# A change to a kernel

A Trainium2 kernel in raw Bass. Each change is traced through the code before it is run; then its result is given, and at the end why.

## The inputs

From the reference program:

~~~python
D_MODEL = 1024
BATCH = 1
SEQ = 512
DEPTH = 2
DEC_BATCH = 8
DEC_SEQ = 4
PAST_LEN = 2048
PAGE_SIZE = 128
SSM_GROUP = 16
N_GROUPS = D_MODEL // SSM_GROUP
SSM_STATE = 64
HEAD_DIM = 64
N_HEADS = D_MODEL // HEAD_DIM
N_KV_HEADS = 4
Q_PER_KV = N_HEADS // N_KV_HEADS
WINDOW = 128
NUM_BUCKETS = 32
MAX_DISTANCE = 128
D_FF = ((8 * D_MODEL // 3 + 127) // 128) * 128
CONV_WIDTH = 3
PLE_DIM = 256
N_A_LAYERS = DEPTH // 2
N_B_LAYERS = DEPTH - N_A_LAYERS
EPS = 1e-6
kernel_name = 'yoco_s5_swa_sink_convffn_step'
~~~

The reference program's inputs, by name, type and shape:

~~~text
x_prompt: float32 [1, 512, 1024]
x_sample: float32 [8, 4, 1024]
state_ssm_re: float32 [1, 8, 64, 64]
state_ssm_im: float32 [1, 8, 64, 64]
state_ffn_conv: float32 [2, 8, 2, 5632]
cache_k_win: float32 [8, 128, 4, 64]
cache_v_win: float32 [8, 128, 4, 64]
p_prompt: float32 [2, 1, 512, 256]
p_sample: float32 [2, 8, 4, 256]
g_mix: float32 [2, 1024]
g_ffn: float32 [2, 1024]
g_ple: float32 [2, 1024]
ssm_lam_re: float32 [1, 64, 64]
ssm_lam_im: float32 [1, 64, 64]
ssm_log_dt: float32 [1, 64]
ssm_b_re: float32 [1, 64, 64, 16]
ssm_b_im: float32 [1, 64, 64, 16]
ssm_c_re: float32 [1, 64, 16, 64]
ssm_c_im: float32 [1, 64, 16, 64]
ssm_d: float32 [1, 1024]
w_glu: float32 [1, 1024, 2048]
b_glu: float32 [1, 2048]
g_kv: float32 [1024]
w_k: float32 [1024, 256]
w_v: float32 [1024, 256]
k_norm: float32 [64]
w_q: float32 [1, 1024, 1024]
q_norm: float32 [1, 64]
sinks: float32 [1, 16]
w_o: float32 [1, 1024, 1024]
rel_bias: float32 [32, 16]
w_up: float32 [2, 1024, 5632]
conv_w: float32 [2, 3, 5632]
conv_b: float32 [2, 5632]
w_down: float32 [2, 2816, 1024]
w_ple_in: float32 [2, 256, 1024]
w_ple_gate: float32 [2, 1024, 1024]
~~~

## The kernel

This version passes the check below. Parts that the changes do not touch are left out, as marked.

~~~python
import math
from contextlib import ExitStack
import numpy as np
import concourse.bass as bass
from concourse import mybir
F32 = mybir.dt.float32
F32R = mybir.dt.float32r
I32 = mybir.dt.int32
ALU = mybir.AluOpType
ACT = mybir.ActivationFunctionType
AX_X = mybir.AxisListType.X
P = 128
D = 1024
KC = D // P
SEQ = 512
NSEQ = 8
STEPS = 4
NTOK = SEQ + NSEQ * STEPS
# ... lines 19 to 21 left out
CH = 8
NB = SEQ // CH
NU_ = NB + NSEQ
NC_ = NB + 2 * NSEQ
NBL = D // 16
PAIRS = 32
FQ = 4
CG = 16
FF = 2816
FC = FF // P
# ... lines 32 to 53 left out
V_GMIX, V_GFFN, V_GPLE, V_GKV, V_D, V_BGLU, V_KN, V_QN, V_N = 0, 16, 32, 48, 56, 64, 80, 81, 82
def constants():
# ... lines 56 to 75 left out
    for row in range(P):
        c[row, C_MSK + row % CG] = 1.0
# ... lines 78 to 80 left out
class Chain:
    def __init__(self, eng, sem):
        self.eng, self.sem, self.base, self.k, self.i, self.per = eng, sem, 0, 0, None, 0
# ... lines 84 to 86 left out
        at = self.base + self.k
# ... lines 88 to 91 left out
    def leave(self, turns):
        assert self.k == self.per, (self.k, self.per)
        self.base += turns * self.per
        self.k, self.i = 0, None
def build(nc, x_prompt, x_sample, state_ssm_re, state_ssm_im, state_ffn_conv, cache_k_win, cache_v_win,
# ... lines 97 to 101 left out
    with ExitStack() as ctx:
# ... lines 103 to 127 left out
        def sem(name):
            name, _ = shared(name)
            if name not in sems:
                sems[name] = ctx.enter_context(nc.semaphore(name))
            return sems[name]
# ... lines 133 to 136 left out
        ctx.enter_context(nc.sbuf_tensor("arena", [P, room // 4 - 8], F32))
        class Region:
            def __init__(self, at):
                self.at = at
            def __call__(self, name, shape, dt=F32):
                t = nc.alloc_sbuf_tensor_at(name, shape, dt, offset=self.at)
                self.at += (int(np.prod(shape[1:])) * 4 + 31) // 32 * 32
                assert self.at <= base + room - 32, (name, self.at - base - room)
# ... lines 145 to 153 left out
        spl_at = perm.at
        SPL = perm("SPL", [P, 2, 2, SLOT, P], F32R)
        wk_at = perm.at
# ... lines 157 to 161 left out
        VEC = perm("VEC", [P, V_N])
        CP = perm("CP", [P, 2, 4, FC * 2])
# ... lines 164 to 171 left out
        PC = nc.alloc_sbuf_tensor_at("PC", [P, PAIRS, 2, CH, CG], F32, offset=n_at)
        early = Region(n_at + 2 * PAIRS * CH * CG * 4)
        TAB = early("TAB", [P, 2, 1024])
        KKE = early("KKE", [P, KC // 2, 2 * CH - 1, CG])
        SSQ = early("SSQ", [P, CH])
        RST = early("RST", [P, CH])
        MSK = early("MSK", [P, CG])
        DG = early("DG", [P, KC, CG])
        DGV = early("DGV", [P, KC])
        assert early.at <= spl_at
# ... lines 182 to 188 stand in the diff
        assert scr.at <= wk_at
        DEC = nc.alloc_sbuf_tensor_at("DEC", [P, PAIRS, NB], F32, offset=wk_at)
        TV = nc.alloc_sbuf_tensor_at("TV", [P, 2, NSEQ, PAIRS], F32, offset=wk_at)
        Z = nc.alloc_sbuf_tensor_at("Z", [P, KC, 2, NTOK], F32R, offset=perm.at)
        XS = nc.alloc_sbuf_tensor_at("XS", [P, CH, D], F32, offset=perm.at)
        KT = [nc.alloc_sbuf_tensor_at("KT%d" % h, [P, KC // 2, 8, CH * CG], F32, offset=o) for h, o in
              ((0, perm.at + KC * NTOK * 4), (1, n_at))]
        BD = nc.alloc_sbuf_tensor_at("BD", [P, 2, PAIRS, 2 * CG], F32, offset=perm.at + KC * NTOK * 4 - 8192)
        BN = nc.alloc_sbuf_tensor_at("BN", [PAIRS, 2, P, CG], F32, offset=n_at)
        ph1 = Region(perm.at + 2 * KC * NTOK * 4)
        uz_at = ph1.at
        UZ = ph1("UZ", [P, NBL, NC_])
        ca_at = ph1.at
        CA = ph1("CA", [P, 2, PAIRS, CH + 1, CG])
        PR = ph1("PR", [P, PR_ROWS, PAIRS])
        h0_at = ph1.at
        H0 = ph1("H0", [P, 2, NSEQ, PAIRS])
        VSM = ph1("VSM", [P, 2, NSEQ, PAIRS])
        FS = ph1("FS", [P, 2, PAIRS])
        hsv_at = ph1.at
        HSV = ph1("HSV", [P, 2, 2, FQ, NU_ + 1])
        ZTK = ph1("ZTK", [P, CH, P])
        CN = nc.alloc_sbuf_tensor_at("CN", [PAIRS, 2, 2, CG, 64], F32, offset=ca_at)
        BC = nc.alloc_sbuf_tensor_at("BC", [P, 2, PAIRS, CG], F32, offset=hsv_at)
        FSO = nc.alloc_sbuf_tensor_at("FSO", [PAIRS, 2, P], F32, offset=h0_at + 2 * NSEQ * PAIRS * 4)
        VSO = nc.alloc_sbuf_tensor_at("VSO", [P, 2, 2, P], F32, offset=h0_at)
        stg = Region(uz_at)
        LAMS = stg("LAMS", [64, P])
        VECS = stg("VECS", [V_N, P])
        CPS = stg("CPS", [88, 4, P])
        STS = stg("STS", [P, 2, 2, P])
        LD2 = stg("LD2", [2, PAIRS])
        SEL = stg("SEL", [2, P])
        G2 = stg("G2", [2, PAIRS * CG])
        GS = stg("GS", [P, PAIRS * CG])
        SQJ = stg("SQJ", [P, D])
        assert stg.at <= uz_at + NBL * NC_ * 4
# ... lines 226 to 237 left out
        YS = yst("YS", [P, 4, D])
        YSS = yst("YSS", [32, D])
# ... lines 240 to 245 left out
        at = Region(perm.at)
# ... lines 247 to 270 left out
        assert ug.at <= nl_at + KC * NTOK * 4
        PB0 = nc.alloc_sbuf_tensor_at("PB0", [P, 4, 256], F32, offset=perm.at + (2 * KC - 2) * NTOK * 4)
        ACC = ctx.enter_context(nc.psum_tensor("ACC", [P, 4, 512], F32))
        SS = ctx.enter_context(nc.psum_tensor("SS", [P, 2, 512], F32))
        MI = ctx.enter_context(nc.psum_tensor("MI", [P, 2, 512], F32))
        ZB = (MI[:], ACC[:, 2:4, :])
        ZH, ZL = Z[:, :, 0, :], Z[:, :, 1, :]
        PA = SS[:, 0, 256:512].rearrange("p (j q) -> p j q", q=PAIRS)
        EA = ACC[:, 2:4, :].rearrange("p b n -> p (b n)")
        XB = (MI[:, 0], MI[:, 1], ACC[:, 0], ACC[:, 1])
        XG = [(h, NBL // 2 * h + b, min(6, NBL // 2 - b)) for h in range(2) for b in range(0, NBL // 2, 6)]
        ROW = (2 * CH - 1) * CG
        TAPS = ROW * (KC // 2)
        kernel_rows = [bias_rows.rearrange("h a n -> (h a n)")[P * TAPS * h:P * TAPS * (h + 1)].rearrange(
            "(b c n) -> c b n", c=CG, n=TAPS) for h in range(2)]
        def by_chunk(row):
            return row.rearrange("p (h t) -> p h t", h=2)[:, :, 0:HP].rearrange("p h (c i) -> p h c i", i=CH)
        def by_sample(row):
            return row.rearrange("p (h t) -> p h t", h=2)[:, :, HP:HT].rearrange("p h (b t) -> p h b t", t=STEPS)
        def acc(u):
            return ACC[:, 2 * u:2 * u + 2, 0:HT]
        def halves(row):
            return row.rearrange("p (h t) -> p h t", h=2)
        UPB = ((ACC[:, 0:2, :], ACC[:, 2:4, :]), (SS[:, 0:2, :], MI[:, 0:2, :]))
# ... lines 295 to 307 left out
        def window(h0, h1, t0, rows, cols):
            at0 = 127 - t0
            v = flat[h0:h1, at0:at0 + rows * (BW - 1)].rearrange("h (t s) -> h t s", s=BW - 1)
            return v[:, :, 0:cols]
# ... lines 312 to 319 left out
        def head_rows(a):
            return slice(HD * a, HD * a + HD)
        def block_at(n):
            return HT * (n // 2) + P * (n % 2)
        def outputs_of(g, S2):
            if units[g] is None:
                return [((slice(4 * p2, 4 * p2 + 4), slice(HT * h + HP, HT * h + HT)),
# ... lines 327 to 329 left out
            return [((slice(4 * p2 + r0, 4 * p2 + r0 + 2), slice(block_at(n), block_at(n) + P)),
# ... lines 331 to 338 left out
        def _(sp):
            LOAD = [sem("load0"), sem("load1")]
            with nc.allow_non_contiguous_dma(reason="64 small elements"):
# ... lines 342 to 346 left out
                sp.dma_start(G2[:].rearrange("a (q c) -> a q c", c=CG),
                             g_mix[0].rearrange("(q a c) -> a q c", a=2, c=CG)).then_inc(sem("g_in"), 16)
            for r, src in enumerate((ssm_b_re, ssm_b_im)):
                sp.dma_start(BN[:, r], src[0].rearrange("(q a) s c -> q (a s) c", a=2)).then_inc(sem("b_in"), 16)
            sp.wait_ge(sem("x_pair2"), 16)
            for r, src in enumerate((ssm_c_re, ssm_c_im)):
                sp.dma_start(CN[:, r].rearrange("q a c s -> q (a c s)"),
                             src[0].rearrange("(q a) c s -> q (a c s)", a=2)).then_inc(sem("c_in"), 16)
            with nc.allow_non_contiguous_dma(reason="64 small elements"):
                sp.dma_start(MSK[:], consts[:, C_MSK:C_MSK + CG]).then_inc(sem("mask_in"), 16)
            for at0, src in ((V_GMIX, g_mix), (V_GFFN, g_ffn), (V_GPLE, g_ple)):
                sp.dma_start(VECS[at0:at0 + 16, :], src.rearrange("l (c p) -> (l c) p", p=P)).then_inc(sem("vec_in"), 16)
# ... lines 359 to 364 left out
            for r, src in enumerate((state_ssm_re, state_ssm_im)):
# ... lines 366 to 375 left out
            def stream(name, parts, begin=0):
# ... lines 377 to 384 left out
                if name == "glu":
                    for h in range(2):
# ... lines 387 to 389 left out
                        sp.wait_ge(sem("uz_made"), len(XG))
                        if h:
                            sp.wait_ge(sem("v_made"), KC // 2)
                        sp.wait_ge(sem("kk_out"), 16 * h + 16)
                        for f in range(KC // 2):
                            for j in range(CH):
                                at0 = ROW * f + CG * (CH - 1 - j)
                                sp.dma_start(KT[h][CG * j:CG * j + CG, f],
                                             kernel_rows[h][:, :, at0:at0 + CG * CH]).then_inc(sem("kt_in%d" % (KC // 2 * h + f)), 16)
                    sp.wait_ge(sem("kt_in%d" % (KC - 1)), 16 * CH)
                    turn(0, False)
                    with sp.Fori(1, n) as i:
                        turn(i, True)
                else:
                    with sp.Fori(begin, n) as i:
                        turn(i, True)
            def up_parts(l):
                return lambda i, u: [(RAW[:, u, 0:KC, :], columns(w_up[l], i * P + FF * u))]
            def down_parts(l):
                return lambda i, u: [(RAW[:, u, 0:SLOT, :],
# ... lines 410 to 413 left out
            stream("glu", lambda i, u: [(RAW[:, u, 0:KC, :], columns(w_glu[0], (i + 1) * P + (D * (1 - u) - P)))])
# ... lines 415 to 452 left out
        def _(pool):
            chain = Chain(pool, sem("pool_chain"))
            LOAD = [sem("load0"), sem("load1")]
            PIN = nc.gpsimd
            PIN.memset(XS[64:NC_, 0:CH // 2, :], 0.0).then_inc(sem("xz_set"), 1)
            pool.wait_ge(sem("xz_set"), 1)
            chain.link(PIN.memset(ONES[:], 1.0))
            chain.link(PIN.memset(EPSB[:], EPS))
            chain.link(PIN.memset(BONES[0:64, 64:128], 0.0))
            chain.link(PIN.memset(BONES[64:128, 0:64], 0.0))
            chain.link(PIN.memset(BONES[0:64, 0:64], 1.0))
            chain.link(PIN.memset(BONES[64:128, 64:128], 1.0))
            PIN.memset(TIC[:], 0.0).then_inc(sem("ones_set"), 1)
            pool.wait_ge(sem("ones_set"), 1)
            PIN.memset(KKE[:, :, 0:CH - 1, :], 0.0).then_inc(sem("kz_set"), 1)
            pool.wait_ge(sem("kz_set"), 1)
            def powers(h):
                pairs = slice(PAIRS // 2 * h, PAIRS // 2 * h + PAIRS // 2)
                for at0, n, to, row in ((0, 1, 1, A_RE), (0, 2, 2, A2_RE), (0, 4, 4, A4_RE), (4, 1, 8, A4_RE)):
                    tab = [TAB[:, k, 0:PAIRS // 2 * n * CG].rearrange("p (q c) -> p q c", c=n * CG) for k in range(2)]
                    for o in range(2):
                        for k in range(2):
                            last = PIN.tensor_tensor(tab[k], CA[:, o ^ k, pairs, at0:at0 + n, :].rearrange("p q t c -> p q (t c)"),
                                                     PR[:, row + k, pairs].unsqueeze(2).to_broadcast([P, PAIRS // 2, n * CG]), ALU.mult)
# ... lines 477 to 486 stand in the diff
                w = A4_RE + 2 if lv == 0 else t - 3
                PIN.tensor_tensor(PR[:, X4:X4 + 2, :], PR[:, w:w + 2, :], PR[:, w:w + 2, :], ALU.mult)
                chain.link(PIN.tensor_tensor(PR[:, X6, :], PR[:, w, :], PR[:, w + 1, :], ALU.mult))
                PIN.tensor_tensor(PR[:, t, :], PR[:, X4, :], PR[:, X5, :], ALU.subtract)
                PIN.tensor_tensor(PR[:, t + 2, :], PR[:, X4, :], PR[:, X5, :], ALU.subtract)
                last = PIN.tensor_tensor(PR[:, t + 1, :], PR[:, X6, :], PR[:, X6, :], ALU.add)
                if lv < 5:
                    chain.link(last)
            last.then_inc(sem("turns_ready"), 1)
# ... lines 496 to 506 stand in the diff
                n = i * 2 + strip_of(name, u)
                hi, lo = SPL[:, u, 0, 0:kt, :], SPL[:, u, 1, 0:kt, :]
                pool.wait_ge(LOAD[u], (n - u) * 32 + 64)
                if count:
                    pool.wait_ge(sem("strip_done"), n - 1)
                PIN.tensor_tensor(TIC[:], EPSB[:], EPSB[:], ALU.add)
                PIN.tensor_scalar(hi, RAW[:, u, 0:kt, :], 1.0, 1.0, ALU.mult, ALU.mult).then_inc(sem("high_done"), 1)
                pool.wait_ge(sem("high_done"), n + 1)
                PIN.tensor_tensor(lo, RAW[:, u, 0:kt, :], hi.bitcast(F32), ALU.subtract).then_inc(sem("split_done"), 1)
            def sample_queries():
                pool.wait_ge(sem("strip_done"), first["wo"])
                PIN.memset(QM[:], 0.0).then_inc(sem("qm_zero"), 1)
                pool.wait_ge(sem("qm_zero"), 1)
                pool.wait_ge(sem("head_done"), KC + 2)
                for p2 in range(2):
                    for h in range(2):
                        src = QN[:, 4 * p2:4 * p2 + 4, HT * h + HP:HT * h + HT].rearrange("p r (b t) -> p b r t", t=STEPS)
                        PIN.tensor_scalar(QC[:, p2, 64 * h:64 * h + 64].rearrange("p (b r t) -> p b r t", b=4, r=RQ), src,
                                          1.0, 1.0, ALU.mult, ALU.mult)
                        flat_q = QM[:, p2].rearrange("p b n -> p (b n)")
                        for b in range(4):
                            at0 = (P + 16) * (4 * h + b)
                            last = PIN.tensor_scalar(flat_q[:, at0:at0 + 16].rearrange("p (r t) -> p r t", r=RQ), src[:, b],
                                                     1.0, 1.0, ALU.mult, ALU.mult)
                last.then_inc(sem("smp_placed"), 1)
            def scale(g):
                w0, w = span(g)
                pool.wait_ge(sem("att_recip"), g + 1)
                for j in range(4):
                    last = PIN.tensor_scalar(probs(g)[:, j, w0:w], probs(g)[:, j, w0:w], SM[:, g % 3, 5, j:j + 1], 1.0,
                                             ALU.mult, ALU.mult)
                last.then_inc(sem("att_probs"), 1)
            for name, n in order:
# ... lines 540 to 543 left out
                if name == "wo":
                    split(name, 0, 0, kt, True)
                    for g in range(NU):
                        scale(g)
# ... lines 548 to 554 left out
        def _(pe):
# ... lines 556 to 566 left out
            for r in range(2):
                for c in range(CG):
                    last = tr(ACC[:, 2 + r, PAIRS * c:PAIRS * c + PAIRS], BN[:, r, :, c], IDN[0:PAIRS, 0:PAIRS])
            last.then_inc(sem("b_made"), 1)
            pe.wait_ge(sem("c_in"), 32)
            for r in range(2):
                for c in range(CG):
                    for a in range(2):
                        last = mm(ACC[64 * a:64 * a + 64, r, PAIRS * c:PAIRS * c + PAIRS], CN[:, r, a, c, :],
# ... lines 576 to 582 left out
            for m in range(KC):
                for jh in range(2):
# ... lines 585 to 588 left out
                    for j in range(4):
                        last = turn(XB[2 * (m % 2) + jh][:, NC_ * j:NC_ * j + NC_], XS[0:NC_, 4 * jh + j, P * m:P * m + P], NC_)
                    last.then_inc(sem("x_made"), 1)
            pe.wait_ge(sem("vec_in"), 160)
            pe.wait_ge(sem("x_turned"), 2 * KC)
            turn(ACC[:, 0, 0:V_N], VECS[:], V_N).then_inc(sem("vec_made"), 1)
            pe.wait_ge(sem("cp_in"), 128)
            for t in range(4):
                last = turn(ACC[:, 1, 88 * t:88 * t + 88], CPS[:, t, :], 88)
            last.then_inc(sem("cp_made"), 1)
            pe.wait_ge(sem("st_in"), 64)
            pe.wait_ge(sem("x_turned"), 2 * KC)
            for r in range(2):
                for h in range(2):
                    last = turn(MI[:, r, P * h:P * h + P], STS[:, r, h, :], P)
            last.then_inc(sem("st_made"), 1)
            pe.wait_ge(sem("h0_done"), 2)
            for g, (h, b0, n) in enumerate(XG):
                pe.wait_ge(sem("x_scaled"), CH * (h + 1))
                if g >= 2:
# ... lines 609 to 615 stand in the diff
                for h in range(2):
                    last = mm(SS[:, h, 0:HT], ONES[:], SQS[:, HT * h:HT * h + HT], start=True, stop=True)
                last.then_inc(sem(name + "_total"), 1)
            def turn_b(f):
                pe.wait_ge(sem("pc_ready"), f // 4 + 1)
                pe.wait_ge(sem("uz_done"), len(XG))
                for x in range(2):
                    if f:
                        pe.wait_ge(sem("bt_done"), 2 * f + x - 1)
                    for q in range(2):
                        for r in range(2):
                            at0 = P * (2 * q + r)
                            last = turn(MI[:, x, at0:at0 + P], PC[:, FQ * f + 2 * x + q, r].rearrange("p j c -> p (j c)"), P)
# ... lines 629 to 635 stand in the diff
                        for r in range(2):
                            pair = PAIRS // 2 * h + FQ * f + q
                            mm(out[32 * q:32 * q + 32, P * f:P * f + P], BD[:, r, pair, :],
                               CA[:, r, pair, 0:CH, :].rearrange("p t c -> p (t c)"), start=r == 0, stop=False,
                               skip_group_check=True)
                    last = mm(out[:, P * f:P * f + CG], IDN[:], DG[:, KC // 2 * h + f, :], start=False, stop=True,
                              skip_group_check=True)
                last.then_inc(sem("kk_made"), 1)
            def inputs(f):
                pe.wait_ge(sem("bt_done"), 2 * f + 2)
                if f:
                    pe.wait_ge(sem("v_taken"), f)
                    pe.wait_ge(sem("vsm_done"), f)
                else:
                    pe.wait_ge(sem("vec_done"), 2)
                for q in range(FQ):
                    for r in range(2):
                        for a in range(2):
                            rows = slice(64 * a, 64 * a + 64)
                            last = mm(ACC[rows, r, NU_ * q:NU_ * q + NU_],
                                      PC[:, FQ * f + q, r].rearrange("p j c -> p (j c)")[:, rows],
                                      UZ[:, 8 * f + 2 * q + a, NSEQ:NC_], start=True, stop=True, skip_group_check=True)
                last.then_inc(sem("v_made"), 1)
            def outputs(f):
                par = f % 2
                pe.wait_ge(sem("kt_in%d" % f), 16 * CH)
                if f:
                    pe.wait_ge(sem("y_taken"), f)
                else:
                    pe.wait_ge(sem("kk_taken"), 1)
                for q in range(FQ):
                    for a in range(2):
                        mm(SS[0:NU_, a, P * q:P * q + P], UZ[:, 8 * f + 2 * q + a, 0:NU_], KT[f // 4][:, f % 4, 2 * q + a, :],
# ... lines 669 to 674 stand in the diff
                            rows = slice(64 * a, 64 * a + 64)
                            last = mm(SS[0:NU_, a, P * q:P * q + P], HSV[rows, par, r, q, 0:NU_],
                                      CA[rows, r, FQ * f + q, 1:CH + 1, :].rearrange("p t c -> p (t c)"),
                                      start=False, stop=r == 1, skip_group_check=True)
                last.then_inc(sem("y_made"), 1)
            def turn_z(f):
                pe.wait_ge(sem("y_taken"), f + 1)
                if f >= 2:
                    pe.wait_ge(sem("z_split"), f - 1)
                if f == 1:
                    pe.wait_ge(sem("kk_taken"), 2)
                for i in range(CH):
                    last = turn(ZB[f % 2][:, i // 4, NU_ * (i % 4):NU_ * (i % 4) + NU_], ZTK[0:NU_, i, :], NU_)
                last.then_inc(sem("z_turned"), 1)
            turn_b(0)
            turn_b(1)
# ... lines 691 to 704 stand in the diff
                    if ready:
                        pe.wait_ge(sem(ready), k0 + k + 1 + before(ready))
                    for n, (w, x) in enumerate(((0, xh), (0, xl), (1, xh))):
                        for h in range(2):
                            last = mm(out[:, h, :], SPL[:, u, w, w0 + k, :], x[:, k0 + k, HT * h:HT * h + HT],
                                      start=start and k == 0 and n == 0, stop=stop and k == kt - 1 and n == 2)
                return last
# ... lines 712 to 812 left out
            def ple(l):
# ... lines 814 to 828 left out
                def half_product(out, kt, w0, xh, xl, h):
                    for k in range(kt):
                        for n, (w, x) in enumerate(((0, xh), (0, xl), (1, xh))):
# ... lines 832 to 851 left out
                if l == 1:
# ... lines 853 to 863 left out
                    for m in range(KC - 1):
                        last = turn(ACC[0:32, m // 4, P * (m % 4):P * (m % 4) + P], HSMP[:, m, :], P)
# ... lines 866 to 875 left out
                    turn(ACC[0:32, m // 4, P * (m % 4):P * (m % 4) + P], HSMP[:, m, :], P).then_inc(sem("smp_turned"), 1)
# ... lines 877 to 933 left out
            S = ACC[:].rearrange("p (g a) (b n) -> p g (a b) n", g=2, b=2)
# ... lines 935 to 1043 left out
        def _(act):
            chain = Chain(act, sem("act_chain"))
            A = nc.scalar.activation
            def copy(out, in_, **kw):
                return A(out, in_, ACT.Copy, **kw)
# ... lines 1049 to 1056 left out
            def high_square(name, m, g0, dst, first=False):
# ... lines 1058 to 1060 left out
                gain = VEC[:, g0 + m:g0 + m + 1] if isinstance(m, int) else VEC[:, bass.ds(m + g0, 1)]
                A(dst[:, m, :], H[:, m, :], ACT.Copy, scale=gain).then_inc(sem(name + "_high"), 1)
                A(SQ, H[:, m, :], ACT.Square).then_inc(sem(name + "_sq"), 1)
            def root(name):
# ... lines 1065 to 1068 left out
                A(halves(RSTD[:]), SS[:, :, 0:HT], ACT.Sqrt, bias=EPSB[:], scale=1.0 / D).then_inc(sem(name + "_root"), 1)
            def high(name, of, g0, dst):
                with act.Fori(0, KC) as i:
                    act.wait_ge(sem(of + "_h"), i + 1 + before(of + "_h"))
                    A(dst[:, i, :], H[:, i, :], ACT.Copy, scale=VEC[:, bass.ds(i + g0, 1)]).then_inc(sem(name + "_high"), 1)
            chunks = x_prompt[0].rearrange("(c j) d -> c j d", j=CH)
            act.wait_ge(sem("lam_in"), 48)
            act.dma_start(XS[0:NSEQ, 0:STEPS, :], x_sample).then_inc(sem("x_in"), 16)
            act.dma_start(XS[NU_:NC_, STEPS:CH, :], x_sample).then_inc(sem("x_in"), 16)
            act.wait_ge(sem("xz_set"), 1)
            for i in range(4):
                act.dma_start(XS[NSEQ:NU_, 2 * i:2 * i + 2, :], chunks[:, 2 * i:2 * i + 2, :]).then_inc(sem("x_pair%d" % i), 16)
# ... lines 1081 to 1084 left out
            for j in range(CH):
# ... lines 1086 to 1089 left out
                junk = SQJ[0:NC_, :] if j % 2 else ZTK[0:NC_].rearrange("p i c -> p (i c)")
                A(junk, XS[0:NC_, j, :], ACT.Square, accum_out=SSQ[0:NC_, j:j + 1]).then_inc(sem("x_squared"), 1)
            act.wait_ge(sem("ones_set"), 1)
            act.wait_ge(sem("x_squared"), CH)
            A(RST[0:NC_, :], SSQ[0:NC_, :], ACT.Sqrt, bias=EPSB[0:NC_, :], scale=1.0 / D).then_inc(sem("rs_root"), 1)
            act.wait_ge(sem("c_made"), 1)
            for r in range(2):
                copy(CA[:, r, :, 0, :], ACC[:, r, :].rearrange("p (c q) -> p q c", q=PAIRS), scale=1.0 - 2.0 * r).then_inc(sem("c_turned"), 1)
            for m in range(KC):
                for jh in range(2):
                    act.wait_ge(sem("x_made"), 2 * m + jh + 1)
                    src = XB[2 * (m % 2) + jh][:, 0:4 * NC_].rearrange("p (j c) -> p j c", c=NC_)
                    if jh == 0:
                        copy(by_sample(H[:, m, :]), src[:, :, 0:NSEQ].rearrange("p t (h b) -> p h b t", h=2))
                    copy(by_chunk(H[:, m, :])[:, :, :, 4 * jh:4 * jh + 4],
                         src[:, :, NSEQ:NU_].rearrange("p j (h c) -> p h c j", h=2)).then_inc(sem("x_turned"), 1)
            act.wait_ge(sem("st_made"), 1)
            for r in range(2):
                copy(H0[:, r].rearrange("p b (h q) -> p h b q", h=2),
# ... lines 1109 to 1127 stand in the diff
                pairs = slice(PAIRS // 2 * h, PAIRS // 2 * h + PAIRS // 2)
                for a in range(2):
                    rows = slice(64 * a, 64 * a + 64)
                    last = copy(BD[rows, :, pairs, CG * a:CG * a + CG].rearrange("p r q c -> p q r c"), PC[rows, pairs, :, CH - 1, :])
                last.then_inc(sem("bd_ready"), 1)
                act.wait_ge(sem("bd_ready"), h + 1)
            def turned_b(f):
                for x in range(2):
# ... lines 1136 to 1138 left out
            def kernels(h, src):
                act.wait_ge(sem("kk_made"), h + 1)
                if h:
                    act.wait_ge(sem("kk_out"), 16)
                act.wait_ge(sem("kz_set"), 1)
                copy(KKE[:, :, CH - 1:, :], src.rearrange("p (f t c) -> p f t c", f=KC // 2, c=CG)).then_inc(sem("kk_taken"), 1)
                act.wait_ge(sem("kk_taken"), h + 1)
                nc.scalar.activation(TIC2[:], EPSB[:], ACT.Copy).then_inc(sem("kk_ready"), 1)
            def mirror(k):
                act.wait_ge(sem("rot_made"), k + 1)
                c0 = NB // 2
                lo, hi = ((1, c0 // 2), (c0 // 2, c0))[k]
                for r in range(2):
                    last = copy(EROT[:, r, :, c0 - hi + 1:c0 - lo + 1], EROT[:, r, :, c0 + hi - 1:c0 + lo - 1:-1], scale=1.0 - 2.0 * r)
                    if k == 0:
                        copy(EROT[:, r, :, 0:1], PR[:, TURNS + 15 + r, :].unsqueeze(2), scale=1.0 - 2.0 * r)
                last.then_inc(sem("rot_done"), 1)
            def samples(f):
                act.wait_ge(sem("v_made"), f + 1)
                for r in range(2):
                    last = copy(VSM[:, r, :, FQ * f:FQ * f + FQ].rearrange("p b q -> p q b"),
                                ACC[:, r, 0:NU_ * FQ].rearrange("p (q c) -> p q c", c=NU_)[:, :, NB:NU_])
                last.then_inc(sem("vsm_done"), 1)
                if f >= 2:
                    act.wait_ge(sem("y_made"), f - 1)
                for r in range(2):
                    last = copy(HSV[:, f % 2, r, :, 0:NSEQ], H0[:, r, :, FQ * f:FQ * f + FQ].rearrange("p b q -> p q b"))
                last.then_inc(sem("h0_placed"), 1)
# ... lines 1167 to 1175 left out
            def gelu(f):
# ... lines 1177 to 1179 left out
                    act.wait_ge(sem("z_turned"), f)
                out = ZTK[0:NU_].rearrange("p i (q a c) -> p a q i c", a=2, c=CG)
                for a in range(2):
                    last = A(out[:, a], SS[0:NU_, a, :].rearrange("p (q i c) -> p q i c", q=FQ, i=CH), ACT.Gelu_apprx_tanh)
                last.then_inc(sem("y_taken"), 1)
            blocks_b(0)
            turned_b(0)
# ... lines 1187 to 1209 stand in the diff
            def load_ffn(l):
                c = sem("cst_in%d" % l)
                act.dma_start(CST[:], state_ffn_conv[l].rearrange("b k n -> (b k) n")).then_inc(c, 16)
                act.dma_start(PST[:, 0:4, :], p_prompt[l, 0].rearrange("(b p) d -> p b d", p=P)).then_inc(c, 16)
                act.dma_start(PST[0:32, 4, :], p_sample[l].rearrange("b t d -> (b t) d")).then_inc(c, 16)
            nc.scalar.activation(TIC2[:], EPSB[:], ACT.Sigmoid)
            def gate(i):
                act.wait_ge(sem("strip_done"), i * 2 + 1)
                act.wait_ge(sem("glu_taken1"), i)
                A(halves(SG), acc(0), ACT.Sigmoid, bias=VEC[:, bass.ds(i + (V_BGLU + KC), 1)]).then_inc(sem("glu_taken0"), 1)
            act.wait_ge(sem("strip_done"), 1)
            act.wait_ge(sem("z_split"), KC)
            A(halves(SG), acc(0), ACT.Sigmoid, bias=VEC[:, V_BGLU + KC:V_BGLU + KC + 1]).then_inc(sem("glu_taken0"), 1)
            high_square("n1", 0, V_GFFN, NH, True)
            act.wait_ge(sem("fs_out"), 1)
            for r, (dp, ds_) in enumerate(((ssm_re_p, ssm_re_s), (ssm_im_p, ssm_im_s))):
# ... lines 1226 to 1254 left out
            def up(l):
# ... lines 1256 to 1260 left out
                def taps(i, s_, u):
# ... lines 1262 to 1264 left out
                    copy(up_conv(s_, u), E[:, 2:2 + CONV], scale=CP[:, l, 3, bass.ds(ch, 1)]).then_inc(sem(name + "_newest"), 1)
                    copy(CT[:, ch, :].rearrange("p (j s) -> p j s", s=2),
                         E[:, TAIL0:TAIL0 + 54].rearrange("p (j s) -> p j s", s=6)[:, :, 0:2]).then_inc(sem(name + "_tail"), 1)
                def body(i, s_, end=False):
                    taps(i, s_, 0)
                    act.wait_ge(sem(name + "_cg"), i + 1 + before(name + "_cg"))
                    A(WK[:, 2, 0:CONV], up_conv(s_, 0), ACT.Silu, bias=CP[:, l, 0, bass.ds(i, 1)]).then_inc(sem(name + "_silu"), 1)
# ... lines 1272 to 1285 left out
            def down(l):
# ... lines 1287 to 1298 left out
                def high_square(m):
                    act.wait_ge(sem(norm + "_h"), m + 1 + before(norm + "_h"))
                    act.wait_ge(sem(norm + "_summed"), m + before(norm + "_summed"))
                    gain = VEC[:, g0 + m:g0 + m + 1] if isinstance(m, int) else VEC[:, bass.ds(m + g0, 1)]
                    A(NH[:, m, :], H[:, m, :], ACT.Copy, scale=gain).then_inc(sem(norm + "_high"), 1)
# ... lines 1304 to 1316 left out
            def ple(l):
# ... lines 1318 to 1325 left out
                def take_result(m, u):
                    act.wait_ge(sem("y_turned"), m + 1)
                    cols = slice(P * m, P * m + P) if isinstance(m, int) else bass.ds(m * P, P)
                    copy(YS[:, :, cols], SS[:, u, :].rearrange("p (b n) -> p b n", b=4)).then_inc(sem("y_done"), 1)
                def send(i):
                    act.wait_ge(sem("y_done"), i * 2 + 2)
                    cols = slice(2 * P * i, 2 * P * i + 2 * P) if isinstance(i, int) else bass.ds(i * 2 * P, 2 * P)
                    act.dma_start(y_prompt[0].rearrange("(b p) n -> p b n", p=P)[:, :, cols], YS[:, :, cols]).then_inc(sem("y_out"), 16)
# ... lines 1334 to 1367 left out
                else:
                    act.wait_ge(sem("smp_turned"), 1 + before("smp_turned"))
                    copy(YSS[:, 0:512], ACC[0:32, 0, :]).then_inc(sem("smp_out"), 1)
                    act.wait_ge(sem("y_done"), KC - 1)
                    for h in range(2):
                        act.wait_ge(sem("half_turned"), h + 1 + before("half_turned"))
                        copy(YS[:, 2 * h:2 * h + 2, D - P:D], SS[:, 1 - h, 0:2 * P].rearrange("p (b n) -> p b n", b=2)).then_inc(sem("half_out"), 1)
                        act.wait_ge(sem("half_out"), h + 1 + before("half_out"))
                        act.dma_start(y_prompt[0].rearrange("(b p) n -> p b n", p=P)[:, 2 * h:2 * h + 2, D - 2 * P:D],
                                      YS[:, 2 * h:2 * h + 2, D - 2 * P:D]).then_inc(sem("y_out"), 16)
# ... lines 1378 to 1399 left out
            def head_root(n):
# ... lines 1401 to 1403 left out
                A(halves(SG), SS[:, :, 0:HT], ACT.Sqrt, bias=EPSB[:], scale=1.0 / HD).then_inc(sem("head_root"), 1)
# ... lines 1405 to 1467 left out
            copy(YSS[:, 512:D], ACC[0:32, 1, :]).then_inc(sem("smp_out"), 1)
# ... lines 1469 to 1473 left out
        def _(dve):
# ... lines 1475 to 1478 left out
            cp = nc.vector.tensor_copy
# ... lines 1480 to 1485 left out
            nc.vector.memset(XS[0:NSEQ, CH // 2:CH, :], 0.0).then_inc(sem("xs_zero"), 1)
            dve.wait_ge(sem("lam_turned"), 1)
            cp(PR[:, LR:LR + 2, :].rearrange("p a q -> p (a q)"), SS[:, 0, 0:64])
            cp(pr(X0), SS[:, 0, 64:96]).then_inc(sem("lam_taken"), 1)
            dve.wait_ge(sem("lam_taken"), 1)
            INV = (720.0, 120.0, 24.0, 6.0, 2.0, 1.0)
            def step(n, out, x):
# ... lines 1493 to 1508 left out
                if n == 13:
                    return cp(pr(KI).bitcast(I32), pr(X1))
# ... lines 1511 to 1567 left out
            def squares(at0):
                T(PR[:, X4:X4 + 4, :], PR[:, at0:at0 + 4, :], PR[:, at0:at0 + 4, :], M_)
                return T(PR[:, Y0:Y0 + 2, :], PR[:, at0:at0 + 4:2, :], PR[:, at0 + 1:at0 + 4:2, :], M_)
            def sums(to):
                T(PR[:, to:to + 4:2, :], PR[:, X4:X4 + 4:2, :], PR[:, X4 + 1:X4 + 4:2, :], S_)
                return T(PR[:, to + 1:to + 4:2, :], PR[:, Y0:Y0 + 2, :], PR[:, Y0:Y0 + 2, :], A_)
# ... lines 1574 to 1593 left out
            cp(PA[:, 0:2, :], PR[:, F_RE:F_RE + 2, :])
            cp(PA[:, 2:8, :].rearrange("p (k x) q -> p k x q", x=2),
# ... lines 1596 to 1599 left out
            for r in range(2):
                last = T(BC[:, r], ACC[:, 2 + r, :].rearrange("p (c q) -> p q c", q=PAIRS), GS[:].rearrange("p (q c) -> p q c", c=CG), M_)
# ... lines 1602 to 1615 left out
            both = slice(0, PAIRS)
            link(times_power(0, both, [BC[:, r] for r in range(2)], steps(both, 7, 1), CG))
            for h in range(2):
                pairs = slice(PAIRS // 2 * h, PAIRS // 2 * h + PAIRS // 2)
                link(times_power(2, pairs, steps(pairs, 7, 1), steps(pairs, 6, 1), CG))
                link(times_power(4, pairs, steps(pairs, 6, 2), steps(pairs, 4, 2), 2 * CG))
                if h == 0:
                    dve.wait_ge(sem("rs_root"), 1)
# ... lines 1624 to 1634 stand in the diff
            for lv in range(5):
                m = 2 ** lv
                c0 = NB // 2
                nq = min(PAIRS, 512 // m)
                eb = [x[:, 0:2 * nq * m].rearrange("p (o q c) -> p o q c", o=2, q=nq) for x in (TE[:], EA)]
                for g in range(PAIRS // nq):
                    pairs = slice(nq * g, nq * g + nq)
                    for r in range(2):
                        by = PR[:, TURNS + 3 * lv + r:TURNS + 3 * lv + r + 2, pairs].unsqueeze(3).to_broadcast([P, 2, nq, m])
                        last = T(eb[r], EROT[:, r, pairs, c0:c0 + m].unsqueeze(1).to_broadcast([P, 2, nq, m]), by, M_)
                    link(last)
                    T(EROT[:, 0, pairs, c0 + m:c0 + 2 * m], eb[0][:, 0], eb[1][:, 0], S_)
                    last = T(EROT[:, 1, pairs, c0 + m:c0 + 2 * m], eb[0][:, 1], eb[1][:, 1], A_)
                    if lv == 3:
                        last.then_inc(sem("rot_made"), 1)
                        dve.wait_ge(sem("rot_made"), 1)
                    elif lv < 3:
                        link(last)
            last.then_inc(sem("rot_made"), 1)
            for par in range(2):
                last = nc.vector.memset(HSV[:, par, :, :, NSEQ:NSEQ + 1], 0.0)
            link(last)
            dve.wait_ge(sem("dec_set"), 1)
            def scan(f):
                par = f % 2
                e = [EROT[:, j, FQ * f:FQ * f + FQ, :].unsqueeze(1).to_broadcast([P, 2, FQ, NB]) for j in range(2)]
                dve.wait_ge(sem("v_made"), f + 1)
                dve.wait_ge(sem("vsm_done"), f + 1)
                if f == 0:
                    dve.wait_ge(sem("rot_done"), 2)
                src = ACC[:, 0:2, 0:NU_ * FQ].rearrange("p r (q c) -> p r q c", c=NU_)[:, :, :, 0:NB]
                for j, dst in enumerate((T1, T2)):
# ... lines 1667 to 1713 left out
            def glu(i):
                dve.wait_ge(sem("strip_done"), i * 2 + 2)
                dve.wait_ge(sem("glu_taken0"), i + 1)
                bias = VEC[:, V_BGLU + i:V_BGLU + i + 1] if isinstance(i, int) else VEC[:, bass.ds(i + V_BGLU, 1)]
# ... lines 1718 to 1739 left out
            def low(name, m, g0, hi, lo):
                dve.wait_ge(sem(name + "_high"), m + 1 + before(name + "_high"))
                gain = VEC[:, g0 + m:g0 + m + 1] if isinstance(m, int) else VEC[:, bass.ds(m + g0, 1)]
# ... lines 1743 to 1751 left out
            def up(l):
# ... lines 1753 to 1759 left out
                def conv(i, s_, u):
# ... lines 1761 to 1768 left out
                    STT(C, E[:, 1:1 + CONV], CP[:, l, 2, bass.ds(ch, 1)], C, M_, A_).then_inc(sem(name + "_tap"), 1)
                    dve.wait_ge(sem(name + "_tap"), i * 2 + u + 1 + before(name + "_tap"))
                    STT(C, E[:, 0:CONV], CP[:, l, 1, bass.ds(ch, 1)], C, M_, A_).then_inc(sem(name + ("_cg", "_cv")[u]), 1)
                def body(i, s_):
# ... lines 1773 to 1776 left out
                    S, C, out, bias = WK[:, 2, :], up_conv(s_, 1), up_acc(s_, 0), CP[:, l, 0, bass.ds(i + FC, 1)]
# ... lines 1778 to 1807 left out
            def ple(l):
# ... lines 1809 to 1839 left out
                else:
                    m = KC - 1
                    for h in range(2):
                        half = slice(HT * h, HT * h + HT)
# ... lines 1844 to 1858 left out
            link(TS(VEC[:, V_QN:V_QN + 1], VEC[:, V_QN:V_QN + 1], HD ** -0.5, None, M_))
            def head(n):
# ... lines 1861 to 1863 left out
                STT(row, row, VEC[:, g:g + 1], SG, M_, M_).then_inc(sem("head_done"), 1)
            def sample_bias():
                dve.wait_ge(sem("sbt_in"), 16 * NSEQ * KVH)
                dve.wait_ge(sem("snk_in"), 32)
                link(cp(SBI[:, :, 0:P], SBT[:, :, 0:P]))
# ... lines 1869 to 1899 left out
            S = ACC[:].rearrange("p (g a) (b n) -> p g (a b) n", g=2, b=2)
            def slots(x):
                return x.rearrange("p (a j) -> p a j", a=2)
            def maxima(g):
# ... lines 1904 to 1908 left out
                for j in range(4):
# ... lines 1910 to 1914 left out
                    nc.vector.tensor_tensor_reduce(out=probs(g)[:, j, w0:w], in0=S[:, g % 2, j, w0:w], in1=bias, scale=1.0,
# ... lines 1916 to 1929 left out
            def rest(g):
                dve.wait_ge(sem("att_out"), g + 1)
                for where, src in outputs_of(g, SS):
                    last = cp(output_view(g, XQH, where), src)
# ... lines 1934 to 1958 left out
_OUTS = [(1, SEQ, D), (NSEQ, STEPS, D), (1, 1, 64, 64), (1, 1, 64, 64), (1, NSEQ, 64, 64), (1, NSEQ, 64, 64),
         (2, 1, 2, 2 * FF), (2, NSEQ, 2, 2 * FF), (1, WIN, KVH, HD), (1, WIN, KVH, HD), (NSEQ, WIN, KVH, HD),
         (NSEQ, WIN, KVH, HD)]
def kernel(**inputs):
# ... lines 1963 to 1966 left out
    for name in _INS + ['consts']:
        a = constants() if name == 'consts' else np.ascontiguousarray(inputs[name])
# ... lines 1969 to 1971 left out
    for i, shape in enumerate(_OUTS):
# ... lines 1973 to 1976 left out
~~~

## The check

Each version is built for the chip and then run in the instruction-level simulator with its race detector on. The run must end, and the outputs must be finite and agree with the reference within bounds. A version can fail by a data race, a semaphore race, a deadlock, NaN or inf, wrong values, a read of memory that it has not written, or a refusal by the build. The simulator fills memory that was never written with NaN and refuses most reads of bytes that still belong to an earlier tile. The race detector takes semaphore waits and drains, with what follows from them, as order. Queue order serves between TensorE's matmuls and transposes, except in the row-tile case below; on another engine it does not order a compute instruction's write after an earlier compute instruction's read, whatever the distance. It also counts as data races, when nothing orders them, two engines on one PSUM bank and 32-partition quadrant, reads included; two matmuls from different row tiles of one tiling mode into one bank and quadrant; and two Pool instructions in which different Q7 cores both read or both write the same 16 partitions, the cores being counted from each operand's start partition. A wait on an engine's compute instruction covers its earlier compute instructions. Most reads of SBUF or PSUM bytes last written under another tensor's name are refused, padding included.

## Change 1, to the kernel above

~~~diff
--- before.py
+++ after.py
@@ -182,7 +182,6 @@
         scr = Region(spl_at)
         EROT = scr("EROT", [P, 2, PAIRS, NB])
         V = scr("V", [P, 2, FQ, NB])
-        XN = nc.alloc_sbuf_tensor_at("XN", [P, NBL // 2, CH, CG], F32, offset=spl_at)
         T1 = scr("T1", [P, 2, FQ, NB])
         T2 = scr("T2", [P, 2, FQ, NB])
         TE = nc.alloc_sbuf_tensor_at("TE", [P, 1024], F32, offset=spl_at + (2 * PAIRS * NB + 2 * FQ * NB) * 4)
@@ -477,10 +476,11 @@
                         chain.link(last)
                         last = PIN.tensor_tensor(CA[:, o, pairs, to:to + n, :].rearrange("p q t c -> p q (t c)"),
                                                  tab[0], tab[1], (ALU.add, ALU.subtract)[o])
-                        if not (o == 1 and to == 8):
+                        if o == 1 and to >= 4:
+                            last.then_inc(sem("ca_ready"), 1)
+                            pool.wait_ge(sem("ca_ready"), 2 * h + to // 4)
+                        else:
                             chain.link(last)
-                last.then_inc(sem("ca_ready"), 1)
-                pool.wait_ge(sem("ca_ready"), h + 1)
             pool.wait_ge(sem("powers_in"), 1)
             for lv in range(6):
                 t = TURNS + 3 * lv
@@ -496,11 +496,11 @@
             pool.wait_ge(sem("turns_ready"), 1)
             pool.wait_ge(sem("c_turned"), 2)
             powers(0)
-            pool.wait_ge(sem("x_scaled"), 2 * CH)
-            pool.wait_ge(sem("x_made"), 2 * KC)
-            PIN.memset(BD[:], 0.0).then_inc(sem("bd_zero"), 1)
             chain.link(PIN.tensor_scalar(DEC[:], PR[:, R8, :].unsqueeze(2).to_broadcast([P, PAIRS, NB]), 1.0, 1.0, ALU.mult, ALU.mult))
             PIN.memset(DEC[:, :, 0:1], 0.0).then_inc(sem("dec_set"), 1)
+            pool.wait_ge(sem("x_scaled"), 2 * CH)
+            pool.wait_ge(sem("uz_made"), len(XG))
+            PIN.memset(BD[:], 0.0).then_inc(sem("bd_zero"), 1)
             powers(1)
             pool.wait_ge(sem("h_ready"), KC)
             def split(name, i, u, kt, count):
@@ -609,7 +609,7 @@
                     pe.wait_ge(sem("uz_done"), g - 1)
                 for b in range(n):
                     last = turn(MI[:, g % 2, NC_ * b:NC_ * b + NC_],
-                                XN[0:NC_, b0 - NBL // 2 * h + b].rearrange("p j c -> p (j c)"), NC_)
+                                XS[0:NC_, :, CG * (b0 + b):CG * (b0 + b) + CG], NC_)
                 last.then_inc(sem("uz_made"), 1)
             def total(name):
                 pe.wait_ge(sem(name + "_summed"), KC + before(name + "_summed"))
@@ -629,7 +629,7 @@
                     last.then_inc(sem("bt_made"), 1)
             def kernels(h, out):
                 pe.wait_ge(sem("bd_ready"), h + 1)
-                pe.wait_ge(sem("ca_ready"), h + 1)
+                pe.wait_ge(sem("ca_ready"), 2 * h + 1)
                 pe.wait_ge(sem("dg_ready"), 1)
                 for f in range(KC // 2):
                     for q in range(FQ):
@@ -669,6 +669,8 @@
                            start=q == 0, stop=False, skip_group_check=True)
                 pe.wait_ge(sem("h0_placed"), f + 1)
                 pe.wait_ge(sem("h_ready"), f + 1)
+                if f % (KC // 2) == 0:
+                    pe.wait_ge(sem("ca_ready"), 4 * f // KC + 2)
                 for q in range(FQ):
                     for r in range(2):
                         for a in range(2):
@@ -691,14 +693,16 @@
             kernels(0, SS[:, 1, :])
             inputs(0)
             for f in range(2, KC):
+                if f == KC - 2:
+                    inputs(1)
                 turn_b(f)
             for f in range(KC):
-                if f + 1 < KC:
+                if 1 < f + 1 < KC:
                     inputs(f + 1)
+                if f == 2:
+                    kernels(1, ACC[:, 2, :])
                 if f:
                     turn_z(f - 1)
-                if f == 1:
-                    kernels(1, ACC[:, 2, :])
                 outputs(f)
             def product(u, out, kt, k0, xh, xl, start, stop, w0=0, ready=None):
                 for k in range(kt):
@@ -1109,19 +1113,17 @@
                      MI[:, r, 0:256].rearrange("p (h b q) -> p h b q", h=2, b=NSEQ)).then_inc(sem("h0_done"), 1)
             act.wait_ge(sem("rs_ready"), 1)
             act.wait_ge(sem("x_made"), 2 * KC)
+            def scale_rows(h, j):
+                cols = slice(D // 2 * h, D // 2 * h + D // 2)
+                copy(XS[0:NC_, j, cols], XS[0:NC_, j, cols], scale=RST[0:NC_, j:j + 1]).then_inc(sem("x_scaled"), 1)
+            for j in range(CH):
+                scale_rows(0, j)
             for g, (h, b0, n) in enumerate(XG):
-                if b0 == NBL // 2 * h:
-                    if g:
-                        act.wait_ge(sem("uz_made"), g)
-                    for j in range(CH):
-                        copy(XN[0:NC_, :, j, :], XS[0:NC_, j, D // 2 * h:D // 2 * h + D // 2].rearrange("p (b c) -> p b c", c=CG),
-                             scale=RST[0:NC_, j:j + 1]).then_inc(sem("x_scaled"), 1)
                 act.wait_ge(sem("uz_made"), g + 1)
                 copy(UZ[:, b0:b0 + n, :].rearrange("p b c -> p (b c)"), MI[:, g % 2, 0:NC_ * n]).then_inc(sem("uz_done"), 1)
-            act.wait_ge(sem("vec_made"), 1)
-            copy(VEC[:], ACC[:, 0, 0:V_N]).then_inc(sem("vec_done"), 1)
-            act.wait_ge(sem("cp_made"), 1)
-            copy(CP[:].rearrange("p l v c -> p (l v c)"), ACC[:, 1, 0:352]).then_inc(sem("vec_done"), 1)
+                if g < CH // 2:
+                    scale_rows(1, 2 * g)
+                    scale_rows(1, 2 * g + 1)
             def blocks_b(h):
                 act.wait_ge(sem("bd_zero"), 1)
                 act.wait_ge(sem("pc_ready"), h + 1)
@@ -1187,23 +1189,25 @@
             turned_b(1)
             kernels(0, SS[:, 1, :])
             samples(0)
+            mirror(0)
+            mirror(1)
             for f in range(2, KC // 2):
                 turned_b(f)
             blocks_b(1)
             for f in range(KC // 2, KC):
                 if f == KC - 2:
-                    mirror(0)
-                    mirror(1)
+                    samples(1)
                 turned_b(f)
             for f in range(KC):
-                if f + 1 < KC:
+                if 1 < f + 1 < KC:
                     samples(f + 1)
+                if f == 2:
+                    kernels(1, ACC[:, 2, :])
                 if f:
                     high_z(f - 1)
-                if f == 1:
-                    kernels(1, ACC[:, 2, :])
                 gelu(f)
             high_z(KC - 1)
+            act.wait_ge(sem("vec_done"), 2)
             act.wait_ge(sem("fs_turned"), 1)
             copy(FSO[:].rearrange("q r n -> q (r n)"), MI[0:PAIRS, 1, 0:256])
             copy(VSO[:].rearrange("p r h n -> p (r h n)"), MI[:, 0, :]).then_inc(sem("fs_out"), 1)
@@ -1624,11 +1628,14 @@
                     nc.vector.reciprocal(RST[0:NC_, :], RST[0:NC_, :]).then_inc(sem("rs_ready"), 1)
                 times_power(6, pairs, steps(pairs, 4, 4), steps(pairs, 0, 4), 4 * CG).then_inc(sem("pc_ready"), 1)
                 dve.wait_ge(sem("pc_ready"), h + 1)
-            dve.wait_ge(sem("vec_done"), 1)
+            dve.wait_ge(sem("vec_made"), 1)
+            cp(VEC[:], ACC[:, 0, 0:V_N]).then_inc(sem("vec_done"), 1)
+            dve.wait_ge(sem("cp_made"), 1)
+            cp(CP[:].rearrange("p l v c -> p (l v c)"), ACC[:, 1, 0:352]).then_inc(sem("vec_done"), 1)
+            dve.wait_ge(sem("vec_done"), 2)
             link(T(DGV[:], VEC[:, V_D:V_D + KC], VEC[:, V_GMIX:V_GMIX + KC], M_))
             dve.wait_ge(sem("mask_in"), 16)
             T(DG[:], MSK[:].unsqueeze(1).to_broadcast([P, KC, CG]), DGV[:].unsqueeze(2).to_broadcast([P, KC, CG]), M_).then_inc(sem("dg_ready"), 1)
-            dve.wait_ge(sem("uz_made"), len(XG))
             dve.wait_ge(sem("turns_ready"), 1)
             nc.vector.memset(EROT[:, 0, :, NB // 2:NB // 2 + 1], 1.0)
             link(nc.vector.memset(EROT[:, 1, :, NB // 2:NB // 2 + 1], 0.0))
~~~

### Trace

1. Hunks in order.
- XN (at `spl_at`) is deleted.
- `powers` increments `ca_ready` at `to` 4 and at `to` 8, and waits on each.
- Pool builds DEC before BD, and the BD memset waits `uz_made` 12 instead of `x_made`.
- The UZ transposes read XS with a [80, 8, 16] pattern.
- PE `kernels` waits `2 * h + 1`; `outputs` gains a `ca_ready` wait.
- PE `inputs(1)` moves before `turn_b(6)`, and `kernels(1)` moves to f = 2, before `turn_z(1)`.
- ACT scales XS in place, drops the VEC and CP copies, and moves mirror, samples and kernels; it gains a `vec_done` wait.
- DVE takes the VEC and CP copies from ACC banks 0 and 1 and drops its `uz_made` wait.

2. Sizes. NB = 64, NU_ = 72, NC_ = 80, NTOK = 544. XG has 12 groups: (6,6,6,6,6,2) per half. XS spans `perm.at` + 0..32768, BD + 9216..17408, KT0 + 17408..33792, Z + 0..34816 in chunks of 4352.

3. In-place scaling: can the write of XS meet an older read? The PE readers end with `act.wait_ge(sem("x_made"), 2 * KC)`. The ACT squares read XS, and ACT waited `x_squared` for CH before RST. RST is covered by `rs_ready`. Each copy reads and writes the same elements. Closed.

4. Scaling against the transposes. ACT does 8 copies for h = 0, so `x_scaled` = 8; PE groups 0..5 need 8 and read columns below 512. After groups 0..3 ACT scales rows 0..7 of h = 1, columns 512..1023, which are other bytes. At g = 6 PE needs 16, given after g = 3. PE at g = 5 needs `uz_done` 4, also given. There is no cycle. The last group has b0 = 62, n = 2, columns 992..1023, within D.

5. The operand `XS[0:NC_, :, CG * (b0 + b):...]` has free steps 1024 and 1, counts 8 and 16: 128 elements in j, c order, equal to the old "(j c)". An engine pattern carries step/count pairs (the Trainium skill, SBUF page), dim 0 is the partition and starts at 0, so the hardware form is legal. `turn` stands in omitted lines; whether it or the builder insists on a two-dimensional operand is not visible. This remains a small open risk.

6. BD memset and KT0 over XS. Pool waits `x_scaled` 16 and `uz_made` 12. The last PE reader of XS carries `uz_made` 12 and PE's earlier `x_made` reads are covered by it. ACT's last write is `x_scaled` 16. The KT0 DMAs wait `sp.wait_ge(sem("uz_made"), len(XG))`, and those transposes themselves waited for `x_scaled` 16. Closed.

7. `ca_ready` by hand. powers(0): `to` = 4 gives 1, wait 0 + 1; `to` = 8 gives 2, wait 2. powers(1): 3 and 4. Slots 4..7 written by `to` = 4 are waited for before `to` = 8 reads slot 4. `kernels(h)` reads slots 0..7 after 1 or 3, while in half h Pool has at most slot 8 left to write: different bytes. `outputs(0)` waits 2; `outputs(4)` waits 16 // 8 + 2 = 4. Slot 8 is covered for all pairs. The `link` for `o` = 0 stays, and TAB reuse in powers(1) follows the wait of 2.

8. DEC early: it reads PR row R8 and writes `wk_at`. The printed users there are DEC and TV; scr ends at or before `wk_at`. The memset of column 0 follows a `chain.link`, and DVE waits `dec_set`. No printed line uses those bytes earlier; the perm lines there are omitted.

9. VEC and CP on DVE. PE writes ACC bank 0 after `x_turned` 16, then bank 1. DVE reads bank 0 after `vec_made` while PE may write bank 1: different banks. Bank 1 is read after `cp_made`. ACT at that time reads MI. `inputs(0)` rewrites banks 0 and 1 only after `vec_done` 2. DVE waits 2 before DGV. ACT waits 2 before its gate bias. An earlier VEC read inside the omitted `high_z` would still follow `z_turned`, hence `inputs(0)` and `vec_done`.

10. Removed `uz_made` wait on DVE: EROT no longer shares bytes with XN. TE lies at + 18432, past EROT and V. EA is ACC banks 2 and 3, whose b_made contents DVE itself consumed into BC before; XB uses MI and ACC 0, 1. Does PE reach ACC 2 while EA is live? `kernels(1)` comes after `outputs(1)`, which waited `h_ready` 2, after the rotation build. Closed.

11. Mirror early: ACT waits `rot_made` 1 after level 3, reads columns 33..47 and writes 17..31 and 0. DVE at level 4 reads 32..47 and writes 48..63. Mirror(1) waits 2. scan(0) waits `rot_done` 2. DVE needs `turns_ready`, `vec_made`, `cp_made`, `mask_in` on the way, none of which needs ACT beyond the mirror. No cycle.

12. `inputs(1)` before `turn_b(6)`: waits `bt_done` 4, `v_taken` 1, `vsm_done` 1. scan(0) needs `v_made` 1, `vsm_done` 1, `rot_done` 2, `dec_set` 1. ACT gives samples(0) and both mirrors before turned_b(2). PE runs turn_b(2..5), ACT the matching turned_b(2..5), then PE `inputs(1)` and ACT `samples(1)`. The orders match. blocks_b(1) waits Pool's `bd_zero` and DVE's `pc_ready` 2, both earlier. samples(1) writes HSV parity 1, first use, so it needs no `y_made`. The BC bytes under HSV were last read before `pc_ready`. The guard `1 < f + 1 < KC` then issues 2..7 once each on PE and ACT.

13. `kernels(1)` at f = 2. PE: inputs(3), kernels(1), turn_z(1), outputs(2). ACT: samples(3), kernels(1), high_z(1), gelu(2). inputs(3) needs `v_taken` 3 and `vsm_done` 3, from work at f = 1; samples(3) needs `y_made` 2, from outputs(1). turn_z(1) writes ACC 2, 3 and waits `kk_taken` 2, which ACT gives before high_z(1). No earlier turn_z touched bank 2, since turn_z(0) uses MI.

14. Does Z overwrite BD before `kernels(1)` now that it is later? Chunks 0 and 1 end at 8704, below 9216. Chunk 2 comes only from turn_z(2), at f = 3, after `kernels(1)` on PE. This is closed with 512 bytes to spare. KT0 at 17408 is chunk 4, after outputs(3).

15. KT1 over PC pairs 0..15 waits `v_made` 4 = inputs(3). PE's turn_b reads are earlier; ACT's turned_b writes precede through `bt_done`. `kk_out` 32 follows kernels(1) at f = 2, well before outputs(4) waits on `kt_in4`. No deadlock.

16. Weighing. No printed line gives a fault. The riskiest new access is the transposed read of the in-place scaled XS under later BD, KT0 and Z writers; it is closed by `pool.wait_ge(sem("uz_made"), len(XG))` and the same wait on SP. The doubts left are the unseen `turn` with a three-dimensional operand and the unseen bodies around `scan`. The forecast is a pass.

Verdict before the run: it passes the check (chance of passing: 82 in 100).

### Result

The version was refused by the build.

~~~text
AssertionError: matmul: the stationary operand (lhsT) lowers to [[8192, 80], [1024, 8], [1, 16]], which must be a [K, M] pattern with exactly one free dimension (got 3 dims including the partition dim); slice or rearrange lhsT so its free dims merge (the compiler back end: "RHS AP can only have one free dimension")
  line 1981, in kernel: build(nc, *args)
  line 554, in build: @block.tensor
  line 611, in _: last = turn(MI[:, g % 2, NC_ * b:NC_ * b + NC_],
  line 559, in turn: return tr(out, in_, IDN[0:rows, 0:rows])
~~~

## Trying a fix

Step 5 left this operand open; the build refuses it. `turn` hands its source to `tr` as `lhsT`. For `XS[0:NC_, :, CG * (b0 + b):...]` that is 80 partitions, 8 rows at step 1024 and 16 elements at step 1, two free dimensions that cannot merge. Deleting XN set this off: its rows held j and c contiguously. A repair must supply the 128 elements of each block in one free dimension. Permuting half 0 inside XS would overwrite unread rows, so it goes to a 16384-byte XN at `uz_at + 4096`, over staging that is dead after `rs_ready` and `st_made`. Half 1 then packs four blocks per row into half 0's spent columns of XS. EROT stays apart from XN, and half 1's scaling stays interleaved. No other printed transpose has this slip.

~~~diff
--- before.py
+++ after.py
@@ -198,4 +198,5 @@
         uz_at = ph1.at
         UZ = ph1("UZ", [P, NBL, NC_])
+        XN = nc.alloc_sbuf_tensor_at("XN", [P, NBL // 2, CH, CG], F32, offset=uz_at + 4096)
         ca_at = ph1.at
         CA = ph1("CA", [P, 2, PAIRS, CH + 1, CG])
@@ -609,6 +610,10 @@
                     pe.wait_ge(sem("uz_done"), g - 1)
                 for b in range(n):
-                    last = turn(MI[:, g % 2, NC_ * b:NC_ * b + NC_],
-                                XS[0:NC_, :, CG * (b0 + b):CG * (b0 + b) + CG], NC_)
+                    k = b0 - NBL // 2 * h + b
+                    if h:
+                        src = XS[0:NC_, k // 4, P * (k % 4):P * (k % 4) + P]
+                    else:
+                        src = XN[0:NC_, k].rearrange("p j c -> p (j c)")
+                    last = turn(MI[:, g % 2, NC_ * b:NC_ * b + NC_], src, NC_)
                 last.then_inc(sem("uz_made"), 1)
             def total(name):
@@ -1115,6 +1120,12 @@
             act.wait_ge(sem("x_made"), 2 * KC)
             def scale_rows(h, j):
-                cols = slice(D // 2 * h, D // 2 * h + D // 2)
-                copy(XS[0:NC_, j, cols], XS[0:NC_, j, cols], scale=RST[0:NC_, j:j + 1]).then_inc(sem("x_scaled"), 1)
+                src = XS[0:NC_, j, D // 2 * h:D // 2 * h + D // 2]
+                if h:
+                    dst = XS[0:NC_, :, 0:D // 2].rearrange("p s (b j c) -> p s b j c", j=CH, c=CG)[:, :, :, j, :]
+                    src = src.rearrange("p (s b c) -> p s b c", s=CH, c=CG)
+                else:
+                    dst = XN[0:NC_, :, j, :]
+                    src = src.rearrange("p (b c) -> p b c", c=CG)
+                copy(dst, src, scale=RST[0:NC_, j:j + 1]).then_inc(sem("x_scaled"), 1)
             for j in range(CH):
                 scale_rows(0, j)
~~~

Every stationary operand of the UZ transposes is now 128 contiguous elements. XN ends exactly at UZ's 20480 bytes; UZ group g ends at 1920(g + 1), below the consumed XN end of 4096 + 3072(g + 1). Half 1 is scaled after `uz_made` 1, hence after all eight half 0 copies. Semaphore counts do not change. Risks are an unseen late user of the staging bytes, the copy with three free dimensions, and a fault elsewhere in change 1 that the refusal hid; a pass is likelier. Chance of passing: 77 in 100.

The patched version failed with a data race.

~~~text
RaceCondition: Single-core race (core 0)
WRITE(RAW_52) without proper synchronization with prior op READ(TAB_65) which is Pool instruction #95, but this WRITE is only synchronized with Pool instructions through #89. The current op is SDMA packets on HWDGE queue of SP (qSPDynamicHW) engines 0,1,2,3,4,5,6,7,8,9,10,11,12,13,14,15 (#99 on engine 0).
Prior Instruction I-752 :  PL TensorTensor wait:S[pool_chain]>=46 out=[dt.float32@CA_87_set+7040:[[9216, 128], [144, 16], [1, 16]]] in=[dt.float32@TAB_65_set:[[2048, 128], [1, 256]], dt.float32@TAB_65_set+1024:[[2048, 128], [1, 256]]] op=AluOpType.subtract  update:S[ca_ready]++1
[cut]
~~~

### A second try, on top of the first

The first fault is gone; the version builds, and a fault in change 1 that the refusal hid now shows. The message, cut at its end, sets SP's DMA write of RAW against I-752, Pool #95, which reads TAB. Offset 7040 = 4608 + 2304 + 128 makes it the last product of `powers(1)`, `to` = 8. Six instructions make up `to` = 8, so #89 ends `to` = 4, where `ca_ready` becomes 3. SP's order comes from `kk_out` 32, hence `kernels(1)`, whose wait change 1 moved to `2 * h + 1` = 3. Formerly that wait covered all of `powers(1)`. A repair must order RAW's first load after `ca_ready` 4. SP waits there, so `kernels` keeps its earlier start. PE's other dependents follow `outputs(4)`, which waits for 4.

~~~diff
--- before.py
+++ after.py
@@ -398,4 +398,5 @@
                                              kernel_rows[h][:, :, at0:at0 + CG * CH]).then_inc(sem("kt_in%d" % (KC // 2 * h + f)), 16)
                     sp.wait_ge(sem("kt_in%d" % (KC - 1)), 16 * CH)
+                    sp.wait_ge(sem("ca_ready"), 4)
                     turn(0, False)
                     with sp.Fori(1, n) as i:
~~~

A wait for 4, the final count of `ca_ready`, covers Pool through #95, so every TAB access precedes the loads of `turn(0, False)` and those after it. Pool reaches 4 without anything from these loads, so no cycle arises. No count or space changes. The risk is another ordering that rested on the old `kernels` wait, a RAW load in a left-out line before this wait, or a fault later in the run. Chance of passing: 83 in 100.

The patched version passed the check.

The run confirms both repairs together in the simulator; the patched version was not run on a chip. The patch cures both faults but gives up in-place scaling: XN returns for half 0, and the first RAW load waits for `powers(1)`. "UZ group g ends at 1920(g + 1)" fails at g = 5, whose two blocks end at 10240, with XN consumed to 20480; still safe. The staging's death and the `kk_out` chain rest partly on left-out lines.

## Why change 1 failed

Two rules decide. First, outside DoubleRow mode the stationary operand of a matmul, a transpose's input included, must lower to a `[K, M]` pattern with one free dimension; the build's message states the pattern. The removed XN met it, because ACT wrote each block's j and c side by side and PE merged them with `.rearrange("p j c -> p (j c)")`.

Second, a DMA write into bytes that Pool still reads needs a wait that covers that read. RAW is loaded over TAB, the scratch of `powers`. Before the change `powers` raised `ca_ready` once per half, after its last product, and `kernels(h)` waited for `h + 1`. SP's wait for `kk_out` therefore also stood behind all of `powers(1)`. Moving the wait to `2 * h + 1` was right for the CA slots that `kernels` reads, but it took this second protection away.

On a chip. The build refuses this version, so no program exists and nothing reaches a chip.

The trace in hindsight. Step 5 went wrong. It computed the right pattern, "free steps 1024 and 1, counts 8 and 16", and called the hardware form legal from the SBUF page's step/count pairs. The narrower rule for a stationary operand comes on top of that general encoding. The step then left the two-dimensional form as "a small open risk", and step 16 wrote "No printed line gives a fault" and forecast a pass over it, though the changed line itself held the fault. The printed lines point the other way: `turn_b` merges its two free dimensions of PC by a rearrange, and BN, XS, VECS, CPS and STS are turned with one. The changed line was the only printed PE transpose whose input kept two free dimensions that cannot merge.

Step 7 fell short as well. It followed `ca_ready` to the readers of CA and to TAB's reuse inside `powers`, but not to whoever next writes TAB's bytes. RAW's place and the `dma_start` that loads it stand in left-out lines, so the overlap could not be read from the printed code. That the weakened wait also carried order for SP, through `kernels(1)` and `kk_out`, was there to ask about. The patched version passed with step 7's counts unchanged and one more wait on SP.

To carry over. When a change drops a packed staging buffer and feeds TensorE from a strided slice, write the step/count list of the stationary operand (a transpose's input included) and check that its free dimensions merge into one. When it weakens a wait, also list every later read or write that was ordered only through that wait, of the producer's scratch as well as its result.
